# A change to a kernel

A Trainium2 kernel in Tile for eight cores. Each change is traced through the code before it is run; then its result is given, and at the end why.

## The inputs

From the reference program:

~~~python
D_MODEL = 1024
BATCH = 1
SEQ = 512
DEPTH = 1
ATTN_HEADS = 8
HEAD_DIM = 64
ATTN_WIDTH = ATTN_HEADS * HEAD_DIM
IDX_HEADS = 8
IDX_DIM = 64
TOPK_MAX = 256
Q_BLOCK = 128
POOL_WINDOWS = (2, 4, 8, 16)
POOL_GROUPS = len(POOL_WINDOWS)
POOL_WIDTH = D_MODEL - ATTN_WIDTH
POOL_GROUP_DIM = POOL_WIDTH // POOL_GROUPS
REL_BUCKETS = 32
REL_MAX_DIST = 128
N_GROUPS = 4
EXPERTS_PER_GROUP = 8
N_EXPERTS = N_GROUPS * EXPERTS_PER_GROUP
TOP_K_INNER = 2
D_EXPERT = 256
LN_EPS = 1e-5
DEEPNORM_ALPHA = (2 * DEPTH) ** 0.25
DEEPNORM_BETA = (8 * DEPTH) ** -0.25
Q_OFF = 0
K_OFF = Q_OFF + ATTN_WIDTH
V_OFF = K_OFF + ATTN_WIDTH
IQ_OFF = V_OFF + ATTN_WIDTH
IK_OFF = IQ_OFF + IDX_HEADS * IDX_DIM
IW_OFF = IK_OFF + IDX_DIM
P_OFF = IW_OFF + IDX_HEADS
IN_WIDTH = P_OFF + POOL_WIDTH
kernel_name = 'hybrid_dsa_pool_hmoe_deepnorm'
_drawn_inputs = setup_float32
def setup_float32(seed: int = 0) -> dict:
    key = jax.random.key(0)
    ks = jax.random.split(key, 17)
    nrm = lambda k, shape, s: jax.random.normal(k, shape, jnp.float32) * s
    col_scale = jnp.ones((IN_WIDTH,), jnp.float32).at[V_OFF:IQ_OFF].set(DEEPNORM_BETA)
    return {
        'x': nrm(ks[0], (BATCH, SEQ, D_MODEL), 1.0),
        'w_in': nrm(ks[1], (DEPTH, D_MODEL, IN_WIDTH), D_MODEL ** -0.5) * col_scale,
        'w_pool': nrm(ks[2], (DEPTH, POOL_GROUPS, POOL_GROUP_DIM, POOL_GROUP_DIM), POOL_GROUP_DIM ** -0.5),
        'pool_scale': 1.0 + nrm(ks[3], (DEPTH, POOL_WIDTH), 0.05),
        'w_out': nrm(ks[4], (DEPTH, D_MODEL, D_MODEL), D_MODEL ** -0.5) * DEEPNORM_BETA,
        'rel_bias': nrm(ks[5], (REL_BUCKETS, ATTN_HEADS), 0.5),
        'ln1_g': 1.0 + nrm(ks[6], (DEPTH, D_MODEL), 0.05),
        'ln1_b': nrm(ks[7], (DEPTH, D_MODEL), 0.02),
        'w_r1': nrm(ks[8], (DEPTH, D_MODEL, N_GROUPS), D_MODEL ** -0.5),
        'b_r1': nrm(ks[9], (DEPTH, N_GROUPS), 0.01),
        'w_r2': nrm(ks[10], (DEPTH, D_MODEL, N_EXPERTS), D_MODEL ** -0.5),
        'b_r2': nrm(ks[11], (DEPTH, N_EXPERTS), 0.01),
        'w_gate': nrm(ks[12], (DEPTH, N_EXPERTS, D_MODEL, D_EXPERT), D_MODEL ** -0.5),
        'w_up': nrm(ks[13], (DEPTH, N_EXPERTS, D_MODEL, D_EXPERT), D_MODEL ** -0.5),
        'w_down': nrm(ks[14], (DEPTH, N_EXPERTS, D_EXPERT, D_MODEL), D_EXPERT ** -0.5) * DEEPNORM_BETA,
        'ln2_g': 1.0 + nrm(ks[15], (DEPTH, D_MODEL), 0.05),
        'ln2_b': nrm(ks[16], (DEPTH, D_MODEL), 0.02),
    }
def setup_float32(seed=0):
    import zlib
    import numpy as np
    out = dict(_drawn_inputs(seed))
    spreads = {}
    factors = {'pool_scale': 3.225, 'rel_bias': 2.778, 'b_r1': 29.891, 'b_r2': 8.0, 'ln2_b': 2.861}
    for name, (base, spread) in spreads.items():
        noise = np.random.default_rng([zlib.crc32(name.encode()), seed]).standard_normal(out[name].shape)
        drawn = base * np.exp(spread * noise) if base else spread * noise
        out[name] = __import__('jax').numpy.asarray(drawn.astype(out[name].dtype))
    for name, factor in factors.items():
        out[name] = (out[name] * factor).astype(out[name].dtype)
    return out
def setup_inputs():
    return {k: jnp.asarray(v).astype(jnp.bfloat16) for k, v in setup_float32(0).items()}
~~~

## The kernel

This version passes the check below. Parts that the changes do not touch are left out, as marked.

~~~python
import math
from statistics import NormalDist
import ml_dtypes
import numpy as np
import concourse.bass as bass
from concourse import mybir
from concourse.libnrt import PhysicalAddress, get_dma_mask_from_physical, logical_to_physical_core_id
F = mybir.ActivationFunctionType
A = mybir.AluOpType
X = mybir.AxisListType.X
BF = mybir.dt.bfloat16
F32 = mybir.dt.float32
U32 = mybir.dt.uint32
I32 = mybir.dt.int32
ENG = mybir.EngineType
NEG = -1.0e30
LOW = -(2.0 ** 127)
ALPHA = 2.0 ** 0.25
EPS = 1e-5
GROUP = [list(range(8))]
CAP = 64
NIT = 4
def input_shard_spec():
    c = ("core_a", "core_b", "hbm")
    return {
        "x": (None, c, None),
        "w_gate": (None, c, None, None),
        "w_up": (None, c, None, None),
        "w_down": (None, c, None, None),
    }
def _rel_bucket(n):
    n = np.maximum(n, 0)
    nf = np.maximum(n, 1).astype(np.float32)
    large = 16 + (np.log(nf / np.float32(16)) / np.float32(math.log(8.0)) * np.float32(16)).astype(np.int32)
    large = np.minimum(large, 31)
    return np.where(n < 16, n, large)
def _consts():
    bf = ml_dtypes.bfloat16
    ident = np.eye(128, dtype=np.float32)
# ... lines 40 to 47 left out
    quad = np.tile(np.eye(32, dtype=np.float32), (4, 4)) / 1024.0
# ... lines 49 to 89 left out
def kernel(tc, ins, outs):
    nc = tc.nc
    PE, V, S, G = nc.tensor, nc.vector, nc.scalar, nc.gpsimd
# ... lines 93 to 98 left out
    tab_d = nc.dram_tensor("tab_scratch", [8, 1024], BF)
# ... lines 100 to 104 left out
        engines={ENG.PE, ENG.Activation, ENG.DVE, ENG.SP}
    ):
        def sb(name, shape, dt=BF, tag=None):
            return sp.tile(shape, dt, name=name, tag=tag or name)
        def ps(shape, dt=F32, tag="b"):
            return pp.tile(shape, dt, name="bank", tag=tag, bufs={"b": 3, "L": 4, "w": 1}[tag])
# ... lines 111 to 113 left out
        def warm(n, w=256):
            for _ in range(n * 512 // w):
                PE.matmul(p_warm[:, 0:w], lhsT=wz[:, 0:128], rhs=wz[:, 0:w], start=True, stop=True)
        def fill(n):
            for _ in range(n):
                PE.matmul(p_warm[:, 0:128], lhsT=wz[:, 0:128], rhs=wz[:, 0:128], start=True, stop=True)
# ... lines 120 to 122 left out
        ident = idd[:, 0:128]
# ... lines 124 to 148 left out
        wgu = sb("wgu", [128, 4, 2, 8, 256])
        wd = sb("wd", [128, 4, 2, 1024])
        loads = []
        def load(o, i, depth=3):
            d = nc.sync.dma_start(out=o, in_=i, allow_slow_non_contiguous=True)
            if len(loads) >= depth:
                tc.add_manual_dep(
                    d.ins, loads[-depth].ins.name,
                    mybir.DependencyInfo(mybir.DependencyClass.Sync, mybir.DependencyReason.DATA),
                    reason="bounded queue depth",
                )
            loads.append(d)
            return d
        def gated(d, gate):
            tc.add_manual_dep(
                d.ins, gate.ins.name,
                mybir.DependencyInfo(mybir.DependencyClass.Sync, mybir.DependencyReason.DATA),
                reason="exchange first",
            )
        V.memset(rbx[:], NEG)
        nc.sync.dma_start(out=xin[:], in_=xs_in[:, :])
        S.dma_start(out=idd[:], in_=id_d[:, :])
# ... lines 171 to 175 left out
        S.dma_start(out=row[:], in_=row_d[bass.ds(S.partition_id(), 1), :, :].rearrange("o p f -> (o p) f"))
# ... lines 177 to 217 left out
        S.dma_start(out=ohc[:], in_=oh_d[:, :])
        S.dma_start(out=rbx[0:32, :], in_=ins["rel_bias"][:, :])
# ... lines 220 to 234 left out
        ) as cc:
# ... lines 236 to 251 left out
            def iq_mm(h, p_iq, k0, k1):
                for k in range(k0, k1):
                    for j in (2 * h, 2 * h + 1):
                        PE.matmul(p_iq[:, j - 2 * h, :], lhsT=w_iq[:, k, j * 128:(j + 1) * 128], rhs=xd[:, k, 0, :], start=(k == 0 and j == 2 * h), stop=(k == 7), skip_group_check=True)
            def iq_copy(h, p_iq):
                jj = slice(2 * h, 2 * h + 2)
                V.tensor_copy(iqblk[0:64, jj, 0:64], p_iq[0:64])
                return V.tensor_copy(iqblk[64:128, jj, 64:128], p_iq[64:128])
            p_iq = [ps([128, 2, 64], tag="L") for _ in range(2)]
# ... lines 261 to 272 left out
            fill(4)
            cc.wait_inc(s_ik, i1, acquire=[ikA[:]])
            relu = sb("relu", [128, 4, 512])
            def dots(j):
                p_d = ps([128, 512], tag="L")
                PE.matmul(p_d[:], lhsT=iqblk[:, j, :], rhs=ikA[:], start=True, stop=True)
                return p_d
# ... lines 280 to 305 left out
            G.tensor_tensor(sig[:], mv[:, 1:2], halfc[:], op=A.pow)
            V.scalar_tensor_tensor(t[:], mv[:, 0:1], row[:, 0:1], row[:, 2:3], op0=A.mult, op1=A.add)
            cc.wait_inc(s_x, i2, acquire=[xA[:]])
            tok4 = (pidP % 2) * 256
            win0 = (pidP // 4 + (pidP + 2) // 8) * 128
            PE.matmul(p_s[:], lhsT=ident, rhs=caus[:], start=False, stop=True, skip_group_check=True)
            xb = sb("xb", [128, 512])
            S.activation(xb[:], p_s[:], F.Copy)
            p_k = ps([128, 256], tag="L")
            for k in range(8):
                PE.matmul(p_k[:], lhsT=wk[:, k, :], rhs=xA[:, k, bass.ds(tok4, 256)], start=(k == 0), stop=(k == 7))
            S.activation(ks[:], p_k[:], F.Copy)
            i3 = cc.remote_dma_broadcast_einops(kA[:], ks[:], remote_sem=s_k, repeat="R p f -> S p R f")
            off = 448 - pid * 64 + (pid // 4 + (pid + 2) // 8) * 128
            def toep(head0, nh, step):
                base = tab_d[head0:head0 + 1, bass.ds(off, 256)]
                return bass.AP(tensor=base.tensor, offset=base.offset, ap=[[1, 64], [step * 1024, nh], [1, 256]])
            wo_k = [4, 5, 6, 7, 0, 1, 2, 3]
            def wo_load(n, depth=3):
                for _ in range(n):
                    k = wo_k.pop(0)
                    load(w_o[:, k, :], wout[:, k, :], depth)
# ... lines 328 to 335 left out
            p_q = ps([64, 512], tag="L")
            for k in range(8):
                PE.matmul(p_q[:], lhsT=wq[:, k, :], rhs=xA[:, k, :], start=(k == 0), stop=(k == 7))
            S.activation(qs[:], p_q[:], F.Copy, scale=0.125)
            i3q = cc.remote_dma_broadcast_einops(qA[:], qs[:], remote_sem=s_q, rearrange="R p (S f) -> S p R f")
            p_vu = ps([128, 4, 128])
            for tt in range(4):
                for k in range(8):
                    PE.matmul(p_vu[:, tt, :], lhsT=xA[:, k, tt * 128:(tt + 1) * 128], rhs=wvu[:, k, :, :].rearrange("p a f -> p (a f)"), start=(k == 0), stop=(k == 7))
            vs_done = S.activation(vs[:], p_vu[:, :, 0:64], F.Copy)
            S.activation(us[:], p_vu[:, :, 64:128], F.Copy)
            warm(3)
            i4 = cc.remote_dma_broadcast_einops(vA[:], vs[:].rearrange("p t f -> p (t f)"), remote_sem=s_v, repeat="R p f -> S p R f")
            def gated_wo(n, gate):
                n0 = len(loads)
                wo_load(n)
                gated(loads[n0], gate)
            junk = sb("junk", [128, 512])
            cnt = sb("cnt", [128, NIT + 1], F32)
            tm = sb("tm", [128, 1], F32)
            V.scalar_tensor_tensor(t[:], sig[:], row[:, 1:2], t[:], op0=A.mult, op1=A.add)
            V.tensor_scalar(dn[:], row[:, 4:4 + NIT], sig[:], None, op0=A.mult)
            for n in range(NIT):
                c = cnt[:, n:n + 1]
                V.tensor_scalar(junk[:], xb[:], t[:], 0.0, op0=A.is_ge, op1=A.add, accum_out=c)
                V.scalar_tensor_tensor(tm[:], dn[:, n:n + 1], -121.0, t[:], op0=A.mult, op1=A.add)
                V.scalar_tensor_tensor(t[:], c, dn[:, n:n + 1], tm[:], op0=A.mult, op1=A.add)
            ind = sb("ind", [128, 512], F32)
            m = sb("m", [128, 1], F32)
# ... lines 365 to 370 left out
            bad = sb("bad", [128, 2], F32)
            V.tensor_scalar(ind[:], p_s[:], t[:], 0.0, op0=A.is_ge, op1=A.add, accum_out=c)
            V.scalar_tensor_tensor(y[:], ind[:], LOW, p_s[:], op0=A.mult, op1=A.add)
            V.tensor_tensor(m[:], row[:, 3:4], c, op=A.subtract)
            V.max(v8[:, 0:8], y[:])
            V.tensor_scalar(pen[:], row[:, 10:26], m[:], LOW, op0=A.is_ge, op1=A.mult)
            V.tensor_scalar(bad[:, 0:1], m[:], 16.5, None, op0=A.is_gt)
            V.scalar_tensor_tensor(v8b[:, 0:8], v8[:, 0:8], LOW / 2, pen[:, 0:8], op0=A.max, op1=A.add)
            V.scalar_tensor_tensor(bad[:, 1:2], m[:], -0.5, bad[:, 0:1], op0=A.is_lt, op1=A.add)
            p_fl = ps([1, 1])
            PE.matmul(p_fl[:], lhsT=bad[:, 1:2], rhs=onec[:], start=True, stop=True)
            fl = sb("fl", [1, 1], I32)
            S.activation(fl[:], p_fl[:], F.Copy)
            p_pl = ps([64, 4, 128])
            for o in range(4):
                PE.matmul(p_pl[:, o, :], lhsT=us[:, o, :], rhs=band[:, 0 if o == 0 else 1, :], start=True, stop=(o == 0))
                if o:
                    PE.matmul(p_pl[:, o, :], lhsT=us[:, o - 1, :], rhs=band[:, 2, :], start=False, stop=True)
            cc.wait_inc(s_q, i3q, acquire=[qA[:]])
            for a in range(2):
                pr = slice(a * 64, a * 64 + 64)
                S.activation(qblk[pr, :, a * 64:a * 64 + 64], qA[:].rearrange("p (j a) f -> p a j f", a=2)[:, a], F.Copy)
            V.match_replace(ind[:], v8b[:, 0:8], y[:], LOW)
            V.max(v8[:, 8:16], ind[:])
            V.scalar_tensor_tensor(v8b[:, 8:16], v8[:, 8:16], LOW / 2, pen[:, 8:16], op0=A.max, op1=A.add)
            V.match_replace(y[:], v8b[:, 8:16], ind[:], LOW)
            fv = nc.values_load(fl[0:1, 0:1], engines=(ENG.DVE,), min_val=0, max_val=128)
            V.tensor_scalar(mb[:], y[:], -1.0e38, NEG, op0=A.is_gt, op1=A.mult)
            p_sc = ps([128, 4])
            for g in range(4):
                PE.matmul(p_sc[:, g:g + 1], lhsT=psrow[0:1, g * 128:(g + 1) * 128], rhs=ones[0:1, 0:1], start=True, stop=True)
            pls_done = S.activation(pls[:], p_pl[:].rearrange("p a b -> p (a b)"), F.Copy)
            i5 = cc.remote_dma_broadcast_einops(plA[:], pls[:], remote_sem=s_pl, rearrange="R p (S f) -> S p R f")
            G.iota(cf[:, 0:64], [[1, CAP]], base=-4096, channel_multiplier=0, allow_small_or_imprecise_dtypes=True)
            G.iota(cf[:, 64:72], [[CAP, 8]], base=CAP, channel_multiplier=0, allow_small_or_imprecise_dtypes=True)
            S.activation(pscale[:], p_sc[:], F.Copy)
            oA = sb("oA", [128, 2, 8, 256])
            gated(G.memset(oA[:], 0.0), pls_done)
            def small(o, i):
                nc.sync.dma_start(out=o, in_=i, allow_slow_non_contiguous=True)
            def spread(j, n):
                base = ins[n][0:1, :]
                small(gq[:, j, :], bass.AP(tensor=base.tensor, offset=base.offset, ap=[[256, 4], [0, 32], [1, 256]]))
# ... lines 414 to 422 left out
            for e in range(4):
                for m, n in ((0, "w_gate"), (1, "w_up")):
                    src = ins[n][0][e].rearrange("(k p) n -> p k n", p=128)
                    for h in range(2):
                        moe_loads.append((wgu[:, e, m, 4 * h:4 * h + 4], src[:, 4 * h:4 * h + 4]))
            for h in range(2):
                for e in range(4):
                    src = ins["w_down"][0][e].rearrange("(k p) n -> p k n", p=128)
                    moe_loads.append((wd[:, e, :, h * 512:(h + 1) * 512], src[:, :, h * 512:(h + 1) * 512]))
            def moe_load(n, gate=None):
                for _ in range(n):
                    d = load(*moe_loads.pop(0), depth=4)
                    if gate is not None:
                        gated(d, gate)
            moe_load(1)
# ... lines 438 to 443 left out
            p_l = [ps([128, 512], tag="L") for _ in range(4)]
            warm(4)
            cc.wait_inc(s_k, i3, acquire=[kA[:]])
            for j in range(4):
                PE.matmul(p_l[j][:], lhsT=qblk[:, j, :], rhs=kA[:, 2 * j:2 * j + 2, :].rearrange("p t f -> p (t f)"), start=True, stop=False, skip_group_check=True)
                PE.matmul(p_l[j][:, bass.ds(win0, 256)], lhsT=jrev, rhs=bias[:, j, :], start=False, stop=True, skip_group_check=True)
            cc.wait_inc(s_v, i4, acquire=[vA[:]])
            cc.wait_inc(s_pl, i5, acquire=[plA[:]])
        catT = sb("catT", [128, 8, 64])
        with tc.If(fv > 0):
            m8 = sb("m8", [128, 8], F32)
            V.tensor_copy(y[:], p_s[:])
# ... lines 456 to 459 left out
            V.tensor_scalar(y[:], y[:], -1.0e38, NEG, op0=A.is_gt, op1=A.mult)
            V.tensor_tensor(mb[:], y[:], ind[:], op=A.add)
        lg = sb("lg", [128, 4, 512], F32)
        P = sb("P", [128, 4, 512])
# ... lines 464 to 467 left out
        PT = sb("PT", [128, 4, 4, 128])
        def soft1(j):
            V.tensor_tensor_reduce(lg[:, j, :], p_l[j][:], mb[:], -1.0, 3.0e38, A.add, A.min, nmax[:, j:j + 1])
            S.activation(P[:, j, :], lg[:, j, :], F.Exp, scale=-1.0, bias=nmax[:, j:j + 1], accum_out=den[:, j:j + 1])
        def soft2(*js):
            for j in js:
                V.reciprocal(rden[:, j:j + 1], den[:, j:j + 1])
            for j in js:
                V.tensor_scalar(dg[:, j, :], ident, rden[:, j:j + 1], None, op0=A.mult)
        def trans(j):
            p_t = ps([128, 4, 128], tag="L")
            for tt in range(4):
                PE.matmul(p_t[:, tt, :], lhsT=P[:, j, tt * 128:(tt + 1) * 128], rhs=dg[:, j, :], start=True, stop=True)
            return p_t
        def evac(j, p_t, dve):
            if dve:
                V.tensor_copy(PT[:, j], p_t[:])
            else:
                S.activation(PT[:, j], p_t[:], F.Copy)
        def pv(j, tag="b"):
            p_av = ps([128, 64], tag=tag)
            for a in range(2):
                h = 2 * j + a
                for tt in range(4):
                    PE.matmul(p_av[a * 64:a * 64 + 64, :], lhsT=vA[:, h, tt * 64:(tt + 1) * 64], rhs=PT[:, j, tt, a * 64:a * 64 + 64], start=(tt == 0), stop=(tt == 3), skip_group_check=True)
            return p_av
        def cat(j, p_av, dve):
            if dve:
                V.tensor_copy(catT[:, j, :], p_av[:])
            else:
                S.activation(catT[:, j, :], p_av[:], F.Copy)
        def oproj(j):
            for hf in range(2):
                PE.matmul(p_o[hf * 64:hf * 64 + 64, :], lhsT=catT[:, j, :], rhs=w_o[:, j, hf * 512:(hf + 1) * 512], start=False, stop=(j == 3), skip_group_check=True)
        for j in range(3):
            soft1(j)
# ... lines 504 to 508 left out
        V.tensor_tensor(catT[:, 4:8, :], p_m[:], pscale[:].unsqueeze(2).to_broadcast([128, 4, 64]), op=A.mult)
        V.tensor_scalar(dg[:, 0, :], ident, rden[:, 0:1], None, op0=A.mult)
        soft1(3)
        p_o = ps([128, 512])
        def pool_o(k, first=False):
            for hf in range(2):
                PE.matmul(p_o[hf * 64:hf * 64 + 64, :], lhsT=catT[:, k, :], rhs=w_o[:, k, hf * 512:(hf + 1) * 512], start=first, stop=False, skip_group_check=True)
        fill(14)
        pool_o(4, True)
# ... lines 518 to 523 left out
        t2 = trans(2)
        evac(0, t0, False)
        soft2(3)
        evac(1, t1, True)
        t3 = trans(3)
        evac(2, t2, False)
        evac(3, t3, True)
        a0 = pv(0)
        cat(0, a0, False)
        a1 = pv(1)
        cat(1, a1, False)
        a2 = pv(2, "L")
        cat(2, a2, False)
        S.preload_act_table(F.Sqrt)
        oproj(0)
# ... lines 539 to 541 left out
        p_gb = [ps([128, 512], tag="L") for _ in range(2)]
        def spread_gb(j):
            for hf in range(2):
                PE.matmul(p_gb[j][hf * 64:hf * 64 + 64, :], lhsT=ones[0:1, 0:64], rhs=gb[0:1, j, hf * 512:(hf + 1) * 512], start=True, stop=True, skip_group_check=True)
        oproj(2)
        oproj(3)
        p_v1 = ps([128, 1])
        PE.matmul(p_v1[:], lhsT=onesf[:], rhs=epsr[:, 1:2], start=True, stop=False)
        spread_gb(0)
        G.tensor_copy(wr[:, :, :, 0:4], wr1[:])
        G.tensor_copy(wr[:, :, :, 8:40], wr2[:])
        def ln_a(res, parts, w, mat, nm, wn=0):
            yy = sb("yy" + nm, [128, w], F32)
            sq = sb("sq" + nm, [128, w])
            n = len(parts)
            st = sb("st" + nm, [128, 2 * n], F32)
            p_st = ps([128, 2])
            warm(wn)
            PE.matmul(p_st[:], lhsT=onesf[:], rhs=epsr[:], start=True, stop=False)
            for h, p_y in enumerate(parts):
                hs = slice(h * w // n, (h + 1) * w // n)
                V.scalar_tensor_tensor(yy[:, hs], res[:, hs], ALPHA, p_y, op0=A.mult, op1=A.add, accum_out=st[:, 2 * h:2 * h + 1])
                S.activation(sq[:, hs], yy[:, hs], F.Square, accum_out=st[:, 2 * h + 1:2 * h + 2])
                PE.matmul(p_st[:], lhsT=mat, rhs=st[:, 2 * h:2 * h + 2], start=False, stop=(h == n - 1))
            return yy, p_st
        def ln_b(yy, p_st, w, g, nm):
            nv = sb("nv" + nm, [128, 1], F32)
            sd = sb("sd" + nm, [128, 1], F32)
            u1 = sb("u1" + nm, [128, w], F32)
            V.tensor_scalar(nv[:], p_st[:, 0:1], p_st[:, 0:1], p_st[:, 1:2], op0=A.mult, op1=A.subtract)
            S.activation(sd[:], nv[:], F.Sqrt, scale=-1.0)
            V.scalar_tensor_tensor(u1[:], yy[:], p_st[:, 0:1], g, op0=A.subtract, op1=A.mult)
            return sd, u1
        def ln_c(sd, u1, b, o):
            V.reciprocal(sd[:], sd[:])
            return V.scalar_tensor_tensor(o, u1[:], sd[:], b, op0=A.mult, op1=A.add)
        hb = sb("hb", [128, 512])
        yy = sb("yy1", [128, 512], F32)
# ... lines 580 to 584 left out
        p_mu = ps([128, 1])
        hv = [slice(0, 256), slice(256, 512)]
        for h in range(2):
            V.scalar_tensor_tensor(yy[:, hv[h]], xr[:, hv[h]], ALPHA, p_o[:, hv[h]], op0=A.mult, op1=A.add, accum_out=st[:, h:h + 1])
            PE.matmul(p_mu[:], lhsT=pairm[:], rhs=st[:, h:h + 1], start=(h == 0), stop=(h == 1))
        S.activation(sq[:, hv[0]], yy[:, hv[0]], F.Square, accum_out=st[:, 2:3])
        V.scalar_tensor_tensor(sq[:, hv[1]], yy[:, hv[1]], 1.0, yy[:, hv[1]], op0=A.mult, op1=A.mult, accum_out=st[:, 3:4])
        for h in range(2):
            PE.matmul(p_v1[:], lhsT=pairm[:], rhs=st[:, 2 + h:3 + h], start=False, stop=(h == 1))
        V.tensor_copy(nv[:, 1:2], p_mu[:])
        V.scalar_tensor_tensor(u1[:], yy[:], p_mu[:, 0:1], p_gb[0][:], op0=A.subtract, op1=A.mult)
        V.tensor_scalar(nv[:, 0:1], p_mu[:], nv[:, 1:2], p_v1[:, 0:1], op0=A.mult, op1=A.subtract)
        S.activation(sd[:], nv[:, 0:1], F.Sqrt, scale=-1.0)
        spread_gb(1)
        warm(6)
        S.preload_act_table(F.Exp)
        hb_done = ln_c(sd, u1, p_gb[1][:], hb[:])
        hA = sb("hA", [128, 4, 1024], tag="w_iq")
        cA = sb("cA", [128, 4, 4])
        recv = sb("recv", [128, 2, 2, 1024], tag="xA")
        yp = sb("yp", [128, 4, 1024], tag="w_o")
        with tc.collective(replica_groups=GROUP, shared_outs=[hA[:], cA[:], recv[:], oA[:]], sems=9) as cc:
            s_h0, s_h1, s_c = cc.sems[0:3]
            s_y, s_o = cc.sems[3:7], cc.sems[7:9]
            j0 = cc.remote_dma_broadcast_einops(hA[:, :, 0:512], hb[0:64, :], remote_sem=s_h0, repeat="R (t i) f -> S (R i) t f", sizes=dict(t=4, i=16))
            j1 = cc.remote_dma_broadcast_einops(hA[:, :, 512:1024], hb[64:128, :], remote_sem=s_h1, repeat="R (t i) f -> S (R i) t f", sizes=dict(t=4, i=16))
            hT = sb("hT", [128, 2, 4, 64])
            p_h = ps([128, 4, 128], BF)
            for k in range(4):
                PE.transpose(p_h[:, k, :], hb[:].rearrange("p (j k) -> p k j", k=4)[:, k, :], ident)
            hT_done = V.tensor_copy(hT[:].rearrange("p h c t -> p c h t"), p_h[:].rearrange("p c (h t) -> p c h t", h=2))
            moe_load(1, hT_done)
            p_r = ps([64, 40])
            PE.matmul(p_r[:], lhsT=ones[0:1, 0:64], rhs=br[:], start=True, stop=False)
            for k in range(8):
                PE.matmul(p_r[:], lhsT=hT[:, k // 4, k % 4, :], rhs=wr[:, k // 4, k % 4, :], start=False, stop=(k == 7))
            hbq = sb("hbq", [128, 2, 256])
            warm(4)
            p_hq = ps([128, 2, 256])
            for half in range(2):
                for cq in range(4):
                    h0 = (cq // 2) * 64 + half * 32
                    PE.matmul(p_hq[cq * 32:cq * 32 + 32, half, :], lhsT=ident[:, h0:h0 + 32], rhs=hb[:, (cq % 2) * 256:(cq % 2) * 256 + 256], start=(half == 0), stop=True, skip_group_check=True, tile_position=(0, cq * 32))
            warm(6)
            V.tensor_reduce(top1[:, 0:1], p_r[:, 0:4], axis=X, op=A.max)
            gmr = sb("gmr", [64, 8], F32)
            V.match_replace(gmr[:], top1[:], p_r[:, 0:8], LOW)
            ngm = sb("ngm", [64, 1], F32)
            V.tensor_scalar(ngm[:], top1[:, 0:1], -1.0, None, op0=A.mult)
            gpen = sb("gpen", [64, 4], F32)
            V.tensor_scalar(gpen[:], gmr[:, 0:4], LOW / 2, NEG, op0=A.is_gt, op1=A.mult)
            lsel = sb("lsel", [64, 32], F32)
            V.tensor_tensor(lsel[:].rearrange("p (g e) -> p g e", g=4), p_r[:, 8:40].rearrange("p (g e) -> p g e", g=4), gpen[:].unsqueeze(2).to_broadcast([64, 4, 8]), op=A.add)
            eg = sb("eg", [64, 4], F32)
            seg = sb("seg", [64, 1], F32)
# ... lines 640 to 642 left out
            nem = sb("nem", [64, 1], F32)
            V.tensor_scalar(nem[:], em[:, 0:1], -1.0, None, op0=A.mult)
            V.tensor_copy(top2[:, 0:2], em[:, 0:2])
            rseg = sb("rseg", [64, 1], F32)
# ... lines 647 to 650 left out
            E = sb("E", [64, 32], F32)
            S.activation(E[:], lsel[:], F.Exp, bias=nem[:])
            S.preload_act_table(F.Silu)
            S.activation(hbq[:], p_hq[:], F.Copy)
            S.activation(quadm[:], cbf[:, 256:384], F.Copy)
            mrk = sb("mrk", [64, 32], F32)
            V.match_replace(mrk[:], top2[:], lsel[:], LOW)
# ... lines 658 to 665 left out
            spread(1, "ln2_b")
            j2 = cc.remote_dma_broadcast_einops(cA[:], cmb[:], remote_sem=s_c, rearrange="R (t i) (S e) -> S (R i) t e", sizes=dict(t=4, i=16, e=4))
            cc.wait_inc(s_h0, j0, acquire=[hA[:, :, 0:512]])
            cc.wait_inc(s_h1, j1, acquire=[hA[:, :, 512:1024]])
            cc.wait_inc(s_c, j2, acquire=[cA[:]])
            msk = sb("msk", [128, 4, 4])
            V.tensor_scalar(msk[:], cA[:], 0.0, None, op0=A.is_gt)
            p_ca = ps([128, 2, 4])
            p_cb = ps([128, 3, 4])
            p_c = [p_ca[:, 0, :], p_ca[:, 1, :], p_cb[:, 0, :], p_cb[:, 1, :], p_cb[:, 2, :]]
            for tt in range(4):
                for tp in range(tt + 1):
                    PE.matmul(p_c[tt], lhsT=strict if tp == tt else ones, rhs=msk[:, tp, :], start=(tp == 0), stop=(tp == tt))
            for tp in range(4):
                PE.matmul(p_c[4], lhsT=ones, rhs=msk[:, tp, :], start=(tp == 0), stop=(tp == 3))
            posf = sb("posf", [128, 4, 4], F32)
            mx = sb("mx", [1, 1], F32)
            nj = sb("nj", [1, 8], F32)
            nxf = sb("nxf", [1, 1], F32)
            nxi = sb("nxi", [1, 1], I32)
            D = sb("D", [128, 4, 4, CAP])
            xg = sb("xg", [128, 8, 4 * CAP])
            wsl = sb("wsl", [128, 2], F32)
            DT = sb("DT", [128, 2, 4, 128])
            ys = sb("ys", [128, 2, 1024])
            sg = [sb("sg%d" % e, [128, 2, CAP], F32) for e in range(4)]
            aT = [sb("aT%d" % e, [128, 2, CAP]) for e in range(4)]
            yx = sb("yx", [128, 4, 1024], tag="lg")
            small_ops = [
                lambda: None,
                lambda: V.tensor_reduce(mx[:], p_cb[0:1, 2, :], axis=X, op=A.max),
                lambda: V.tensor_scalar(nj[:], thr[0:1, :], mx[:], 0.0, op0=A.is_lt, op1=A.add, accum_out=nxf[:]),
                lambda: V.tensor_scalar(nxi[:], nxf[:], 4.0, None, op0=A.mult),
            ]
            for tt in range(4):
                V.tensor_tensor(D[:, tt], iota.unsqueeze(1).to_broadcast([128, 4, CAP]), p_c[tt].unsqueeze(2).to_broadcast([128, 4, CAP]), op=A.is_equal)
                small_ops[tt]()
            V.tensor_copy(posf[:, 0:2], p_ca[:])
            V.tensor_copy(posf[:, 2:4], p_cb[:, 0:2])
            def gather(kks, acts):
                p_gs = [ps([128, 2, 4 * CAP], tag="L") for _ in kks]
                for tt in range(4):
                    for kk, p_g in zip(kks, p_gs):
                        for b in range(2):
                            k = kk * 2 + b
                            PE.matmul(p_g[:, b, :], lhsT=hA[:, tt, k * 128:(k + 1) * 128], rhs=D[:, tt].rearrange("p e c -> p (e c)"), start=(tt == 0 and b == 0), stop=(tt == 3), skip_group_check=True)
                for kk, p_g, act in zip(kks, p_gs, acts):
                    if act:
                        S.activation(xg[:, kk * 2:kk * 2 + 2, :], p_g[:], F.Copy)
                    else:
                        V.tensor_copy(xg[:, kk * 2:kk * 2 + 2, :], p_g[:])
            gather((0, 1), (True, True))
            nx = nc.values_load(nxi[0:1, 0:1], engines=(ENG.PE, ENG.Activation, ENG.DVE, ENG.Pool, ENG.SP), min_val=0, max_val=32)
            D2 = sb("D2", [128, 4, CAP])
            Dw = sb("Dw", [128, 4, CAP])
            xr2 = sb("xr2", [CAP, 1024], tag="plA")
            xg2 = sb("xg2", [128, 8, CAP], tag="kA")
            DT2 = sb("DT2", [CAP, 4, 128], tag="P")
            ys2 = sb("ys2", [CAP, 1024], tag="relu")
            sg2 = sb("sg2", [CAP, 256], F32)
            ar2 = sb("ar2", [CAP, 256])
            aT2 = sb("aT2", [128, 2, CAP])
            def gate_up(e):
                p_f = ps([128, 2, 2, CAP], tag="L")
                for mm in range(2):
                    for f in range(2):
                        for k in range(8):
                            PE.matmul(p_f[:, mm, f, :], lhsT=wgu[:, e, mm, k, f * 128:(f + 1) * 128], rhs=xg[:, k, e * CAP:(e + 1) * CAP], start=(k == 0), stop=(k == 7))
                S.activation(sg[e][:], p_f[:, 0], F.Silu)
                V.tensor_tensor(aT[e][:], sg[e][:], p_f[:, 1], op=A.mult)
            def down():
                for hf in range(2):
                    for pr in range(2):
                        p_y = ps([128, 512])
                        for a in range(2):
                            e = pr * 2 + a
                            for f in range(2):
                                PE.matmul(p_y[a * 64:a * 64 + 64, :], lhsT=aT[e][:, f, :], rhs=wd[:, e, f, hf * 512:(hf + 1) * 512], start=(f == 0), stop=(f == 1), skip_group_check=True)
                        if pr:
                            V.tensor_scalar(ys[:, pr, hf * 512:(hf + 1) * 512], p_y[:], wsl[:, pr:pr + 1], None, op0=A.mult)
                        else:
                            S.activation(ys[:, pr, hf * 512:(hf + 1) * 512], p_y[:], F.Copy, scale=wsl[:, pr:pr + 1])
            def combine(tts, hf):
                p_ys = [ps([128, 512], tag="L") for _ in tts]
                order = [(pr, a) for pr in range(2) for a in range(2)]
                if tts[0] or hf:
                    order = [(pr, a) for a in range(2) for pr in range(2)]
                for pr, a in order:
                        tt, p_y = tts[a], p_ys[a]
                        PE.matmul(p_y[:], lhsT=DT[:, pr, tt, :], rhs=ys[:, pr, hf * 512:(hf + 1) * 512], start=(pr == 0), stop=(pr == 1))
                for tt, p_y in zip(tts, p_ys):
                    o = yp[:, tt, hf * 512:(hf + 1) * 512]
                    if tt % 2:
                        V.tensor_copy(o, p_y[:])
                    else:
                        S.activation(o, p_y[:], F.Copy)
            gather((2, 3), (False, True))
            p_w = ps([128, 2, 4])
            for pr in range(2):
                for tt in range(4):
                    PE.matmul(p_w[:, pr, :], lhsT=D[:, tt, 2 * pr:2 * pr + 2, :].rearrange("p e c -> p (e c)"), rhs=cA[:, tt, :], start=(tt == 0), stop=(tt == 3))
            for pr in range(2):
                for a in range(2):
                    S.activation(wsl[a * 64:a * 64 + 64, pr:pr + 1], p_w[a * 64:a * 64 + 64, pr, 2 * pr + a:2 * pr + a + 1], F.Copy)
            for pr in range(2):
                p_t = ps([128, 4, 128], BF)
                for tt in range(4):
                    PE.transpose(p_t[:, tt, :], D[:, tt, 2 * pr:2 * pr + 2, :].rearrange("p e c -> p (e c)"), ident)
                V.tensor_copy(DT[:, pr], p_t[:])
            nxv = nc.values_load(nxi[0:1, 0:1], engines=(ENG.DVE,), min_val=0, max_val=32)
            for e in range(4):
                gate_up(e)
            down()
            with tc.If(nx > 0):
                V.memset(yx[:], 0.0)
                with tc.For_i(0, nx) as i:
                    e = i % 4
                    pe = posf[:, :, bass.ds(e, 1)]
                    V.tensor_scalar(pe, pe, -float(CAP), None, op0=A.add)
                    V.tensor_tensor(D2[:], iota.unsqueeze(1).to_broadcast([128, 4, CAP]), pe.to_broadcast([128, 4, CAP]), op=A.is_equal)
                    V.tensor_tensor(Dw[:], D2[:], cA[:, :, bass.ds(e, 1)].to_broadcast([128, 4, CAP]), op=A.mult)
                    for hf in range(2):
                        p_g = ps([CAP, 512])
                        for tt in range(4):
                            PE.matmul(p_g[:], lhsT=D2[:, tt, :], rhs=hA[:, tt, hf * 512:(hf + 1) * 512], start=(tt == 0), stop=(tt == 3))
                        V.tensor_copy(xr2[:, hf * 512:(hf + 1) * 512], p_g[:])
                    p_t = ps([128, 8, CAP], BF)
                    for k in range(8):
                        PE.transpose(p_t[:, k, :], xr2[:, k * 128:(k + 1) * 128], ident[0:CAP, 0:CAP])
                    V.tensor_copy(xg2[:], p_t[:])
                    p_f = ps([CAP, 2, 256])
                    for mm in range(2):
                        for k in range(8):
                            PE.matmul(p_f[:, mm, :], lhsT=xg2[:, k, :], rhs=wgu[:, bass.ds(e, 1), mm, k, :].rearrange("p o f -> p (o f)"), start=(k == 0), stop=(k == 7))
                    S.activation(sg2[:], p_f[:, 0, :], F.Silu)
                    V.tensor_tensor(ar2[:], sg2[:], p_f[:, 1, :], op=A.mult)
                    p_t = ps([128, 2, CAP], BF)
                    for f in range(2):
                        PE.transpose(p_t[:, f, :], ar2[:, f * 128:(f + 1) * 128], ident[0:CAP, 0:CAP])
                    V.tensor_copy(aT2[:], p_t[:])
                    p_t = ps([CAP, 4, 128], BF)
                    for tt in range(4):
                        PE.transpose(p_t[:, tt, :], Dw[:, tt, :], ident)
                    V.tensor_copy(DT2[:], p_t[:])
                    for hf in range(2):
                        hs = slice(hf * 512, (hf + 1) * 512)
                        p_y = ps([CAP, 512])
                        for f in range(2):
                            PE.matmul(p_y[:], lhsT=aT2[:, f, :], rhs=wd[:, bass.ds(e, 1), f, hs].rearrange("p o f -> p (o f)"), start=(f == 0), stop=(f == 1))
                        V.tensor_copy(ys2[:, hs], p_y[:])
                        for tt in range(4):
                            p_y = ps([128, 512])
                            PE.matmul(p_y[:], lhsT=DT2[:, tt, :], rhs=ys2[:, hs], start=True, stop=True)
                            V.tensor_tensor(yx[:, tt, hs], p_y[:], yx[:, tt, hs], op=A.add)
            for half in range(2):
                tp = slice(2 * half, 2 * half + 2)
                for hf in range(2):
                    hs = slice(hf * 512, (hf + 1) * 512)
                    combine((2 * half, 2 * half + 1), hf)
                    with tc.If(nxv > 0):
                        V.tensor_tensor(yp[:, tp, hs], yp[:, tp, hs], yx[:, tp, hs], op=A.add)
                    jy = cc.remote_dma_broadcast_einops(
                        recv[:, half, :, hs], yp[:, tp, hs], remote_sem=s_y[2 * half + hf],
                        rearrange="R (S i) t f -> S (R i) t f", sizes=dict(i=16))
                    cc.wait_inc(s_y[2 * half + hf], jy, acquire=[recv[:, half, :, hs]])
            ob = sb("ob", [128, 2, 256])
            S.preload_act_table(F.Sqrt)
            def z_sum(half):
                p_z = ps([128, 256])
                for cq in range(4):
                    for t in range(2):
                        PE.matmul(p_z[cq * 32:cq * 32 + 32, :], lhsT=cbf[:, 384 + t * 32:416 + t * 32], rhs=recv[:, half, t, cq * 256:cq * 256 + 256], start=(t == 0), stop=(t == 1), skip_group_check=True, tile_position=(0, cq * 32))
                return p_z
            args = []
            for half in range(2):
                p_z = z_sum(half)
                args.append(ln_a(hbq[:, half], [p_z[:]], 256, quadm[:], "2%d" % half))
                if half == 0:
                    args[0] = ln_b(*args[0], 256, gq[:, 0, :], "20")
            ln_c(*args[0], gq[:, 1, :], ob[:, 0])
            args[1] = ln_b(*args[1], 256, gq[:, 0, :], "21")
            ln_c(*args[1], gq[:, 1, :], ob[:, 1])
            for arm in tc.SwitchCoreId([ENG.Pool], n=128):
                me = arm.logical
                first = me - me % 8
                phys = [logical_to_physical_core_id(first + r, arm.node_id_4, trn_type="TRN2") for r in range(8)]
                masks = [get_dma_mask_from_physical(q, phys[0]) for q in phys]
                to = PhysicalAddress.from_phys(phys[0], node_id=arm.node_id_4)
                for half in range(2):
                    cc.remote_dma(oA[:, half, me % 8], ob[:, half], remote_sem=s_o[half], pid=to.pnc, routing_id=to.rid, dma_engine_mask=masks[me % 8])
                if me % 8 == 0:
                    for half in range(2):
                        cc.wait_inc(s_o[half], sum(bin(q).count("1") for q in masks), acquire=[oA[:, half]])
        ov = out.rearrange("(r h t) (c f) -> h c t r f", r=8, h=2, c=4)
        for half in range(2):
            for cq in range(4):
                (nc.sync if cq % 2 else S).dma_start(out=ov[half, cq], in_=oA[cq * 32:cq * 32 + 32, half])
~~~

## The check

Each version is built for the chip and then run in the instruction-level simulator with its race detector on. The run must end, and the outputs must be finite and agree with the reference within bounds. A version can fail by a data race, a semaphore race, a deadlock, NaN or inf, wrong values, a read of memory that it has not written, or a refusal by the build. The simulator fills memory that was never written with NaN and refuses most reads of bytes that still belong to an earlier tile. Tile gives a tile its slot at its first write; tiles of one tag take their slots in the order in which the code first writes them, while other ready work may be reordered; a deadlock over slots is found when the kernel is built.

## Change 1, to the kernel above

~~~diff
--- before.py
+++ after.py
@@ -722,60 +722,9 @@
             xg2 = sb("xg2", [128, 8, CAP], tag="kA")
             DT2 = sb("DT2", [CAP, 4, 128], tag="P")
             ys2 = sb("ys2", [CAP, 1024], tag="relu")
-            sg2 = sb("sg2", [CAP, 256], F32)
+            sg2 = sb("sgo", [CAP, 256], F32)
             ar2 = sb("ar2", [CAP, 256])
-            aT2 = sb("aT2", [128, 2, CAP])
-            def gate_up(e):
-                p_f = ps([128, 2, 2, CAP], tag="L")
-                for mm in range(2):
-                    for f in range(2):
-                        for k in range(8):
-                            PE.matmul(p_f[:, mm, f, :], lhsT=wgu[:, e, mm, k, f * 128:(f + 1) * 128], rhs=xg[:, k, e * CAP:(e + 1) * CAP], start=(k == 0), stop=(k == 7))
-                S.activation(sg[e][:], p_f[:, 0], F.Silu)
-                V.tensor_tensor(aT[e][:], sg[e][:], p_f[:, 1], op=A.mult)
-            def down():
-                for hf in range(2):
-                    for pr in range(2):
-                        p_y = ps([128, 512])
-                        for a in range(2):
-                            e = pr * 2 + a
-                            for f in range(2):
-                                PE.matmul(p_y[a * 64:a * 64 + 64, :], lhsT=aT[e][:, f, :], rhs=wd[:, e, f, hf * 512:(hf + 1) * 512], start=(f == 0), stop=(f == 1), skip_group_check=True)
-                        if pr:
-                            V.tensor_scalar(ys[:, pr, hf * 512:(hf + 1) * 512], p_y[:], wsl[:, pr:pr + 1], None, op0=A.mult)
-                        else:
-                            S.activation(ys[:, pr, hf * 512:(hf + 1) * 512], p_y[:], F.Copy, scale=wsl[:, pr:pr + 1])
-            def combine(tts, hf):
-                p_ys = [ps([128, 512], tag="L") for _ in tts]
-                order = [(pr, a) for pr in range(2) for a in range(2)]
-                if tts[0] or hf:
-                    order = [(pr, a) for a in range(2) for pr in range(2)]
-                for pr, a in order:
-                        tt, p_y = tts[a], p_ys[a]
-                        PE.matmul(p_y[:], lhsT=DT[:, pr, tt, :], rhs=ys[:, pr, hf * 512:(hf + 1) * 512], start=(pr == 0), stop=(pr == 1))
-                for tt, p_y in zip(tts, p_ys):
-                    o = yp[:, tt, hf * 512:(hf + 1) * 512]
-                    if tt % 2:
-                        V.tensor_copy(o, p_y[:])
-                    else:
-                        S.activation(o, p_y[:], F.Copy)
-            gather((2, 3), (False, True))
-            p_w = ps([128, 2, 4])
-            for pr in range(2):
-                for tt in range(4):
-                    PE.matmul(p_w[:, pr, :], lhsT=D[:, tt, 2 * pr:2 * pr + 2, :].rearrange("p e c -> p (e c)"), rhs=cA[:, tt, :], start=(tt == 0), stop=(tt == 3))
-            for pr in range(2):
-                for a in range(2):
-                    S.activation(wsl[a * 64:a * 64 + 64, pr:pr + 1], p_w[a * 64:a * 64 + 64, pr, 2 * pr + a:2 * pr + a + 1], F.Copy)
-            for pr in range(2):
-                p_t = ps([128, 4, 128], BF)
-                for tt in range(4):
-                    PE.transpose(p_t[:, tt, :], D[:, tt, 2 * pr:2 * pr + 2, :].rearrange("p e c -> p (e c)"), ident)
-                V.tensor_copy(DT[:, pr], p_t[:])
-            nxv = nc.values_load(nxi[0:1, 0:1], engines=(ENG.DVE,), min_val=0, max_val=32)
-            for e in range(4):
-                gate_up(e)
-            down()
+            aT2 = sb("aTo", [128, 2, CAP])
             with tc.If(nx > 0):
                 V.memset(yx[:], 0.0)
                 with tc.For_i(0, nx) as i:
@@ -817,17 +766,83 @@
                             p_y = ps([128, 512])
                             PE.matmul(p_y[:], lhsT=DT2[:, tt, :], rhs=ys2[:, hs], start=True, stop=True)
                             V.tensor_tensor(yx[:, tt, hs], p_y[:], yx[:, tt, hs], op=A.add)
+            def gate_up(e):
+                p_f = ps([128, 2, 2, CAP], tag="L")
+                for mm in range(2):
+                    for f in range(2):
+                        for k in range(8):
+                            PE.matmul(p_f[:, mm, f, :], lhsT=wgu[:, e, mm, k, f * 128:(f + 1) * 128], rhs=xg[:, k, e * CAP:(e + 1) * CAP], start=(k == 0), stop=(k == 7))
+                S.activation(sg[e][:], p_f[:, 0], F.Silu)
+                V.tensor_tensor(aT[e][:], sg[e][:], p_f[:, 1], op=A.mult)
+            def down(*parts):
+                    for hf, pr in parts:
+                        p_y = ps([128, 512])
+                        for a in range(2):
+                            e = pr * 2 + a
+                            for f in range(2):
+                                PE.matmul(p_y[a * 64:a * 64 + 64, :], lhsT=aT[e][:, f, :], rhs=wd[:, e, f, hf * 512:(hf + 1) * 512], start=(f == 0), stop=(f == 1), skip_group_check=True)
+                        if pr:
+                            V.tensor_scalar(ys[:, pr, hf * 512:(hf + 1) * 512], p_y[:], wsl[:, pr:pr + 1], None, op0=A.mult)
+                        else:
+                            S.activation(ys[:, pr, hf * 512:(hf + 1) * 512], p_y[:], F.Copy, scale=wsl[:, pr:pr + 1])
+            acc = {}
+            def mix(tt, hf, pr):
+                if pr == 0:
+                    acc[tt, hf] = ps([128, 512], tag="L")
+                p_y = acc[tt, hf]
+                PE.matmul(p_y[:], lhsT=DT[:, pr, tt, :], rhs=ys[:, pr, hf * 512:(hf + 1) * 512], start=(pr == 0), stop=(pr == 1))
+                if pr == 1:
+                    o = yp[:, tt, hf * 512:(hf + 1) * 512]
+                    if tt % 2:
+                        V.tensor_copy(o, p_y[:])
+                    else:
+                        S.activation(o, p_y[:], F.Copy)
+            def send(half, hf):
+                tp = slice(2 * half, 2 * half + 2)
+                hs = slice(hf * 512, (hf + 1) * 512)
+                with tc.If(nxv > 0):
+                    V.tensor_tensor(yp[:, tp, hs], yp[:, tp, hs], yx[:, tp, hs], op=A.add)
+                return cc.remote_dma_broadcast_einops(
+                    recv[:, half, :, hs], yp[:, tp, hs], remote_sem=s_y[2 * half + hf],
+                    rearrange="R (S i) t f -> S (R i) t f", sizes=dict(i=16))
+            p_w = ps([128, 2, 4])
+            for pr in range(2):
+                for tt in range(4):
+                    PE.matmul(p_w[:, pr, :], lhsT=D[:, tt, 2 * pr:2 * pr + 2, :].rearrange("p e c -> p (e c)"), rhs=cA[:, tt, :], start=(tt == 0), stop=(tt == 3))
+            for pr in range(2):
+                for a in range(2):
+                    S.activation(wsl[a * 64:a * 64 + 64, pr:pr + 1], p_w[a * 64:a * 64 + 64, pr, 2 * pr + a:2 * pr + a + 1], F.Copy)
+            for pr in range(2):
+                p_t = ps([128, 4, 128], BF)
+                for tt in range(4):
+                    PE.transpose(p_t[:, tt, :], D[:, tt, 2 * pr:2 * pr + 2, :].rearrange("p e c -> p (e c)"), ident)
+                V.tensor_copy(DT[:, pr], p_t[:])
+            nxv = nc.values_load(nxi[0:1, 0:1], engines=(ENG.DVE,), min_val=0, max_val=32)
+            for e in range(4):
+                gate_up(e)
+            down((0, 0), (0, 1), (1, 0))
+            for tt, pr in ((0, 0), (1, 0), (0, 1), (1, 1)):
+                mix(tt, 0, pr)
+            down((1, 1))
+            jy = {}
+            jy[0, 0] = send(0, 0)
+            mix(0, 1, 0)
+            mix(1, 1, 0)
+            mix(2, 0, 0)
+            mix(2, 0, 1)
+            mix(0, 1, 1)
+            mix(1, 1, 1)
+            jy[0, 1] = send(0, 1)
+            mix(3, 0, 0)
+            mix(3, 0, 1)
+            jy[1, 0] = send(1, 0)
+            for tt in (2, 3):
+                for pr in range(2):
+                    mix(tt, 1, pr)
+            jy[1, 1] = send(1, 1)
             for half in range(2):
-                tp = slice(2 * half, 2 * half + 2)
                 for hf in range(2):
-                    hs = slice(hf * 512, (hf + 1) * 512)
-                    combine((2 * half, 2 * half + 1), hf)
-                    with tc.If(nxv > 0):
-                        V.tensor_tensor(yp[:, tp, hs], yp[:, tp, hs], yx[:, tp, hs], op=A.add)
-                    jy = cc.remote_dma_broadcast_einops(
-                        recv[:, half, :, hs], yp[:, tp, hs], remote_sem=s_y[2 * half + hf],
-                        rearrange="R (S i) t f -> S (R i) t f", sizes=dict(i=16))
-                    cc.wait_inc(s_y[2 * half + hf], jy, acquire=[recv[:, half, :, hs]])
+                    cc.wait_inc(s_y[2 * half + hf], jy[half, hf], acquire=[recv[:, half, :, hf * 512:(hf + 1) * 512]])
             ob = sb("ob", [128, 2, 256])
             S.preload_act_table(F.Sqrt)
             def z_sum(half):
~~~

### Trace

1. Hunks in order.
 - Hunk 1, renames: `sg2` takes name and tag "sgo" instead of "sg2", and `aT2` takes "aTo" instead of "aT2". Shapes are unchanged.
 - Hunk 1, removals: `gate_up`, `down`, `combine`, the call `gather((2, 3), (False, True))`, the `p_w`/`wsl` block, the `DT` transposes, the `nxv` load, the four `gate_up(e)` calls and `down()` leave the place before `with tc.If(nx > 0):`.
 - Hunk 2, additions after the overflow loop: `gate_up`, `down(*parts)`, `mix` (PSUM tag "L"), `send`, the `p_w`/`wsl` block, the `DT` transposes, `nxv`, then an interleaved order of `down`, `mix` and `send`.
 - Hunk 2, end: the old half/hf loop of combine, add, broadcast and wait becomes a loop of four waits on `s_y[0..3]`.

2. The renames. The list `sg = [sb("sg%d" % e, ...)]` includes the name "sg2" for e = 2, and `aT` likewise includes "aT2". With tag equal to name, the loop's old `sg2` shared a tag with `sg[2]`. With the loop now first, is a tag order inverted? The names "sgo" and "aTo" separate the tiles, so no slot order arises between them. Growth is 256 × 4 = 1024 bytes for "sgo" and 2 × 64 × 2 = 256 bytes for "aTo" per partition. That is small, and the total cannot be formed because many tiles are in lines left out.

3. The overflow loop, now earlier. What does it read? `posf`, `iota`, `cA`, `hA`, `wgu`, `wd`, `ident`, all written before its new place. It writes `D2`, `Dw`, `xr2`, `xg2`, `DT2`, `ys2` and `yx`. It reads none of `xg`, `DT`, `ys` or `wsl`, so the moved blocks owe it nothing. Its PSUM tiles use tag "b". No "L" tile is held open across it: the two of `gather((0, 1), ...)` are evacuated inside that call by the two `S.activation` copies. This place closes.

4. The removed blocks against the added ones, one by one.
 - `p_w`/`wsl`: present again before `down`.
 - `DT` transposes: present again before `mix`.
 - `nxv`: present again before the first `send`.
 - `gate_up(0..3)`: present again.
 - `down()`: present as parts (0,0), (0,1), (1,0), then (1,1); all four (hf, pr) pairs are covered.
 - `combine`: replaced by `mix`.
 - `gather((2, 3), (False, True))`: is it called anywhere in the new text? The second hunk begins with `def gate_up(e):`, and its calls are `gate_up`, `down`, `mix`, `send`, `ps`, `PE`, `S` and `V` operations, `values_load` and `wait_inc`. No `gather` appears there. Hunk 1 adds only the two renamed lines. The only remaining call, outside the hunks, is `gather((0, 1), (True, True))`.

5. What that remaining call writes. `gather` copies into `xg[:, kk * 2:kk * 2 + 2, :]`. For kk = 0 that is k = 0, 1; for kk = 1 it is k = 2, 3. So `xg`, shaped [128, 8, 256], has k = 0..3 written. The removed call would have written kk = 2 (k = 4, 5, by VectorE) and kk = 3 (k = 6, 7, by ScalarE).

6. Who else could write `xg[:, 4:8]`? `xg2` is a different tile with tag "kA". `xg` comes from `sb("xg", ...)`, with a tag of its own name and no alias in the printed lines. The lines left out all come before these uses, and there is none inside the collective block after `xg` is created. No other writer exists.

7. The reader. `gate_up(0)`, mm = 0, f = 0 runs k = 0..7 with `rhs=xg[:, k, e * CAP:(e + 1) * CAP]`.
 - First trips, k = 0..3: columns 0:64 of written planes.
 - k = 4: `xg[:, 4, 0:64]`, never written under this tile.
 - Last trip, k = 7: likewise unwritten.
 This is outside any `tc.If`, so it runs on every core and every schedule. The bytes are either unwritten SBUF, which the simulator fills with NaN, or bytes of an earlier tile, which it refuses. If the read were let through, the NaN would enter `p_f`, then `sg`, `aT`, `ys` and `yp`, since a matmul sums the k terms in PSUM.

8. Could the build stop earlier, over "L" slots? Tag "L" has 4 slots.
 - The four `gate_up` tiles are each freed by the Silu and the multiply.
 - `mix` first opens (0,0) and (1,0), and both close at pr = 1.
 - Then (0,1), (1,1) and (2,0) are open together, 3 slots; (2,0) closes first, then the other two.
 - Then (3,0) alone, then (2,1), then (3,1).
 The maximum open is 3 of 4, so there is no cycle. Tag "b" has 3 slots: each `p_y` in `down` is evacuated by one ScalarE or VectorE operation before reuse. `p_w` is drained into `wsl`, and each `p_t` into `DT`. No deadlock over slots follows.

9. Order of `ys` and `mix`. `mix(0, 0, 0)` reads `ys[:, 0, 0:512]` from part (0,0); `mix(0, 0, 1)` reads part (0,1); `mix(0, 1, 0)` reads part (1,0); `mix(0, 1, 1)` reads part (1,1). All are written earlier in program order, and Tile tracks those dependencies. Each accumulator sits in its own "L" bank, with start at pr = 0 and stop at pr = 1. The interleaving of open groups therefore stays between banks. The Trainium skill's PSUM page says a first matmul's flag clears the bits only of its own bank, so an open group in another bank keeps its sum.

10. The sends. `send(0, 0)` needs yp tokens 0, 1 at hf 0: (0,0) and (1,0) are closed. `send(0, 1)` follows (0,1) and (1,1). `send(1, 0)` follows (2,0) and (3,0). `send(1, 1)` follows (2,1) and (3,1). Each has its own semaphore `s_y[2 * half + hf]`, used once, and its increment count reaches the matching wait through `jy[half, hf]`. The receiving slices `recv[:, half, :, hs]` are disjoint. The waits now come after all four sends, and `z_sum` still reads `recv` after them. No shared semaphore and no cycle appears.

11. Weighing. The moved loop, tags, slots, sends and semaphores hold on the printed lines. One fault is certain on every schedule: `xg` planes 4..7 lose their only writer, and the first `gate_up` matmul with k = 4 reads them. NaN downstream is a consequence of that read, and wrong values would need finite data that nothing supplies. The forecast is a failure by reading memory never written, with NaN as the alternative label for the same event.

Verdict before the run: it reads memory that it has not written, or goes out of bounds (chance of passing: 2 in 100).

### Result

The version read memory that it had not written, or went out of bounds.

~~~text
concourse.bass_interp.WorkerFailure: Worker process crashed during simulation: 1 (exit code 1), 2 (exit code 1), 3 (exit code 1), 4 (exit code 1), 5 (exit code 1), 6 (exit code 1), 7 (exit code 1), 8 (exit code 1)
Worker 1 raised RuntimeError: Attempt to read data for sbuf tensor xg_904 (id: 129) accessed memory that's uninitialized
(The other workers' errors are in this exception's `raised`, and on stderr.)
~~~

## Trying a fix

Steps 4 to 7 already found this fault. The message names xg_904, read uninitialized on workers 1 to 8: it is `xg`, whose planes 4 to 7 lost their writer when `gather((2, 3), (False, True))` was dropped. A repair has to restore that call before the first `gate_up(e)`; ahead of `p_w`, its old neighbour, keeps the change's order.

~~~diff
--- before.py
+++ after.py
@@ -806,4 +806,5 @@
                     recv[:, half, :, hs], yp[:, tp, hs], remote_sem=s_y[2 * half + hf],
                     rearrange="R (S i) t f -> S (R i) t f", sizes=dict(i=16))
+            gather((2, 3), (False, True))
             p_w = ps([128, 2, 4])
             for pr in range(2):
~~~

The call writes `xg` planes 4 to 7 before any `gate_up` reads them, from `hA` and `D`, which the overflow loop only reads. Its two "L" tiles are evacuated within the call, so at most 3 of 4 slots stay open later. The SBUF total with "sgo" and "aTo", 1280 bytes more per partition, is no longer a risk, since the failing version was built with them. The risk left that the first fault hid is the send and wait order, where the four waits now follow all sends on separate semaphores. Chance of passing: 87 in 100.

The patched version passed the check.

The run confirms that the restored call cures the fault, with real gathered columns in the planes; the patched version was not run on a chip. It gives up no part of the change. Two slips in the forecast: "1280 bytes more per partition" is 768 net, 512 for "sgo" and 256 for "aTo"; and of "`hA` and `D`", the overflow loop reads `hA` but never touches `D`.

## Why change 1 failed

The check's own statement decides the case: a version fails by a read of memory that it has not written. Before the change, the second gather stood ahead of the four `gate_up(e)` calls and filled the planes that the first gather leaves out. The result would be wrong on hardware too (not run): the code would multiply weights for half of `D_MODEL` by whatever bytes SBUF held there.

The trace in hindsight. The verdict was right. Steps 4 and 5 decided it.

Recounted: at most three open "L" accumulators in step 8 and four (hf, pr) parts in step 4 hold, as does the growth of 256 bytes for "aTo" in step 2. Step 2's growth of 1024 bytes for "sgo" is false: 1024 is the size of the new tag. The old shared tag "sg2" was already sized to the larger tile, 1024 bytes, and shrinks to the 2 × 64 × 4 = 512 bytes of `sg[2]`, so the net growth is 512 bytes. The slip is on the safe side and does not touch the verdict. Two lists in the trace are incomplete: step 3 leaves out that the overflow loop also writes `posf`, `sg2`, `ar2` and `aT2`, none of which is read after the loop, and step 4's list of calls in the second hunk leaves out `tc.If` and `cc.remote_dma_broadcast_einops`. Neither gap hides a `gather`.

Step 2's space total rests partly on left-out lines. The failing version was built and reached simulation, so its slots and space sufficed, and the patched version passed with the two "L" tiles of the second gather added. It differs from the failing version only by the restored call, which supports steps 9 and 10 in the simulator.

To carry over. When a change moves a block by deleting and re-adding it, list every call removed and find each one again; for a buffer filled in parts by several calls, count the planes written against the planes the next loop reads.
